# A change to a kernel

A Trainium2 kernel in raw Bass. Each change is traced through the code before it is run; then its result is given, and at the end why.

## The inputs

From the reference program:

~~~python
D_MODEL = 2048
BATCH = 1
SEQ = 256
DEPTH = 1
HEAD_DIM = 128
N_HEADS_FOX = 8
N_HEADS_DIL = 8
DIL_PATTERNS = ((128, 1), (512, 4), (2048, 16))
Q_BLOCK = 128
D_FF = 5632
CONV_WIDTH = 3
EPS = 1e-6
NEG_INF = -1e30
W_FOX = N_HEADS_FOX * HEAD_DIM
W_DIL = N_HEADS_DIL * HEAD_DIM
IN_SPLITS = (W_FOX, W_FOX, W_FOX, N_HEADS_FOX, W_DIL, W_DIL, W_DIL, D_MODEL, D_MODEL)
IN_COLS = sum(IN_SPLITS)
kernel_name = "hybrid_fox_dilated_convffn"
_drawn_inputs = setup_inputs
def setup_inputs(seed: int = 0) -> dict:
    key = jax.random.key(seed)
    ks = jax.random.split(key, 20)
    f32 = jnp.float32
    def nrm(k, shape, scale):
        return jax.random.normal(k, shape, f32) * scale
    return {
        "x": jax.random.normal(ks[0], (BATCH, SEQ, D_MODEL), f32),
        "g_attn": 1.0 + nrm(ks[1], (DEPTH, D_MODEL), 0.02),
        "w_in": nrm(ks[2], (DEPTH, D_MODEL, IN_COLS), D_MODEL ** -0.5),
        "b_forget": 3.0 + nrm(ks[3], (DEPTH, N_HEADS_FOX), 0.5),
        "g_q_fox": 1.0 + nrm(ks[4], (DEPTH, N_HEADS_FOX, HEAD_DIM), 0.02),
        "g_k_fox": 1.0 + nrm(ks[5], (DEPTH, N_HEADS_FOX, HEAD_DIM), 0.02),
        "g_q_dil": 1.0 + nrm(ks[6], (DEPTH, N_HEADS_DIL, HEAD_DIM), 0.02),
        "g_k_dil": 1.0 + nrm(ks[7], (DEPTH, N_HEADS_DIL, HEAD_DIM), 0.02),
        "w_br_fox": nrm(ks[8], (DEPTH, W_FOX, D_MODEL), W_FOX ** -0.5),
        "w_br_dil": nrm(ks[9], (DEPTH, W_DIL, D_MODEL), W_DIL ** -0.5),
        "w_out": nrm(ks[10], (DEPTH, D_MODEL, D_MODEL), D_MODEL ** -0.5),
        "g_ffn": 1.0 + nrm(ks[11], (DEPTH, D_MODEL), 0.02),
        "w_up": nrm(ks[12], (DEPTH, D_MODEL, 2 * D_FF), D_MODEL ** -0.5),
        "w_conv": nrm(ks[13], (DEPTH, CONV_WIDTH, 2 * D_FF), CONV_WIDTH ** -0.5),
        "b_conv": nrm(ks[14], (DEPTH, 2 * D_FF), 0.02),
        "w_down": nrm(ks[15], (DEPTH, D_FF, D_MODEL), D_FF ** -0.5),
    }
def setup_inputs(seed=0):
    import zlib
    import numpy as np
    out = dict(_drawn_inputs(seed))
    spreads = {}
    factors = {'g_attn': 6.108,
     'g_q_fox': 8.0,
     'g_k_fox': 8.0,
     'g_q_dil': 8.0,
     'g_k_dil': 8.0,
     'g_ffn': 3.962,
     'b_conv': 3.969}
    for name, (base, spread) in spreads.items():
        noise = np.random.default_rng([zlib.crc32(name.encode()), seed]).standard_normal(out[name].shape)
        drawn = base * np.exp(spread * noise) if base else spread * noise
        out[name] = __import__('jax').numpy.asarray(drawn.astype(out[name].dtype))
    for name, factor in factors.items():
        out[name] = (out[name] * factor).astype(out[name].dtype)
    return out
~~~

## The kernel

This version passes the check below. Parts that the changes do not touch are left out, as marked.

~~~python
import numpy as np
from contextlib import ExitStack
import concourse.bass as bass
from concourse import mybir
P = 128
SEQ = 256
RT = SEQ // P
DM = 2048
HD = 128
NHEADS = 16
D_FF = 5632
NB = 512
KU = 2
UNIT = KU * NB
UPR = 8
KT = DM // P
RAW_SLOTS = 4
# ... lines 18 to 22 left out
BLOCKS = D_FF // NB
CT = NB // P
RING = 6
QU = 2
HK = KU * QU
# ... lines 28 to 45 left out
    before = 2 * PAIRS if q < QU else 0
# ... lines 47 to 77 left out
GATE_PARTS = ("P3", "P5", "P6")
# ... lines 79 to 104 left out
ROUND_BANKS = ((2, 3), (0, 1), (2, 3))
OUT_BANKS = ((6, 7), (1, 3), (0, 2))
def ffn_units():
# ... lines 108 to 143 left out
    units += [("D", BLOCKS - 2, u) for u in range(LATE - 1, UPR)]
    units += [("D", BLOCKS - 1, u) for u in range(UPR)]
# ... lines 146 to 152 left out
SLOTS = 10
SHIFTED = (14, 15)
def seeded(i):
# ... lines 156 to 161 stand in the diff
    return next((m for m in range(k + 1, len(LOADS)) if slot_of(m) == slot_of(k)), len(LOADS))
def load_count(k):
    before = raw_use(FF_UNIT - 1)[1] if slot_of(k) < RAW_SLOTS else 0
    return before + sum(slot_of(m) == slot_of(k) for m in range(k + 1))
LAST_OWN = ("P5", "P6", "P3", "P1")
# ... lines 167 to 190 left out
def decoder_layer(nc, x, x_t, smalls, consts, w_in, w_fox, w_dil, w_out, w_up, w_down, decay_dram, out):
# ... lines 192 to 200 left out
    w_in_v, w_fox_v, w_dil_v = rows_of(w_in), rows_of(w_fox), rows_of(w_dil)
    w_out_v = rows_of(w_out)
    ctx = ExitStack()
    with ctx:
        def sb(name, shape, dt=f32):
            return ctx.enter_context(nc.sbuf_tensor(name, shape, dt))
        def sem(name):
            return ctx.enter_context(nc.semaphore(name))
        raw = sb("raw", [P, RAW_SLOTS, UNIT])
        raw_x = sb("raw_x", [P, QU, UNIT])
        raw_y = sb("raw_y", [P, QU, UNIT])
        w_hi = sb("w_hi", [P, RING, KU, NB], f32r)
        w_lo = sb("w_lo", [P, RING, KU, NB], f32r)
        act_a = sb("actA", [P, KT * 2 * SEQ], f32r)
        act_b = sb("actB", [P, KT * 2 * SEQ], f32r)
        actA = act_a[:, :].rearrange("p (k s) -> p k s", s=2 * SEQ)
# ... lines 217 to 229 left out
        acc = ctx.enter_context(nc.psum_tensor("acc", [P, 8, 512], f32))
        bank = [acc[:, i, :] for i in range(8)]
# ... lines 232 to 238 left out
        xr = work[:, 4096:8192].rearrange("p (r n) -> p r n", r=RT)
        xt = work[:, 0:4096].rearrange("p (k s) -> p k s", k=KT)
# ... lines 241 to 261 left out
        def gate_part(name, kt):
            if name in GATE_PARTS:
                part = parts_g[:, GATE_PARTS.index(name), kt, :]
                return part[:, 0:P], part[:, P:2 * P]
            if name in ("P1", "P7"):
                part = own[:, ("P1", "P7").index(name), kt, :]
# ... lines 268 to 286 left out
        def last_of(name, k):
            if name in LAST_OWN:
                part = own_more[:, LAST_OWN.index(name), k, :]
# ... lines 290 to 296 left out
        def hidden_of(i):
            return actA[:, 2 * CT:3 * CT, :] if i % 2 else actA[:, 3 * CT:4 * CT, :]
# ... lines 299 to 329 left out
        raw_at = [raw[:, s, :] for s in range(RAW_SLOTS)] + [
# ... lines 331 to 344 left out
        slope = st[:, 64:65]
        lf_keep = st[:, 48:64]
        x_in = [sem(f"x_in{r}") for r in range(RT)]
# ... lines 348 to 354 stand in the diff
        x_loaded = [sem(f"x_loaded{q}") for q in range(QX)]
        y_loaded = [sem(f"y_loaded{q}") for q in range(QX)]
        x_summed = [sem(f"x_summed{q}") for q in range(QX)]
        y_summed = [sem(f"y_summed{q}") for q in range(QX)]
        hi_done, lo_done, used = sem("hi_done"), sem("lo_done"), sem("unit_used")
        sums_x, ms_x, rs_x, rs_x8 = sem("sums_x"), sem("ms_x"), sem("rs_x"), sem("rs_x8")
        h_hi, h_lo, ident_in, pad_done, rs_scaled = (
            sem("h_hi"), sem("h_lo"), sem("ident_in"), sem("pad_done"), sem("rs_scaled"))
# ... lines 363 to 381 left out
        gate_ready, val_ready, tap2, conv_done, silu_done = (
            sem("gate_ready"), sem("val_ready"), sem("tap2"), sem("conv_done"), sem("silu_done"))
# ... lines 384 to 389 left out
        a_ready, a_hi, a_lo, d_added = sem("a_ready"), sem("a_hi"), sem("a_lo"), sem("d_added")
        d_seeded = sem("d_seeded")
# ... lines 392 to 396 left out
        biased, slope_now, warm, row0_done = sem("biased"), sem("slope_now"), sem("warm"), sem("row0_done")
# ... lines 398 to 401 left out
        def _(sp):
            def load(R, u, col):
                n = HEAD_AT[R, u]
                if n == RAW_SLOTS:
                    sp.wait_ge(tile_split, KU)
                elif n > RAW_SLOTS:
                    sp.wait_ge(lo_done, n - RAW_SLOTS)
                s = n % RAW_SLOTS
                sp.dma_start(raw[:, s, :].rearrange("p (k n) -> p k n", k=KU),
                             w_in_v[:, KU * u:KU * u + KU, col:col + NB]).then_inc(w_loaded[s], 16)
# ... lines 412 to 450 left out
            def load_unit(unit):
# ... lines 452 to 455 left out
                elif unit[0] == "D":
# ... lines 457 to 461 left out
                sp.dma_start(to, src).then_inc(w_loaded[s], 16)
            for u in range(UPR):
                k = slice(KU * u, KU * u + KU)
                if u == 0:
                    sp.dma_start(raw[:, 0, 0:NB], w_in_v[:, 0, 0:NB]).then_inc(first_tile, 16)
                    sp.dma_start(xt[:, k, :], x_t[:, k, :]).then_inc(xt_in[0], 16)
# ... lines 468 to 478 stand in the diff
                if u == 3:
                    sp.dma_start(xr[:, 1, :], x_rows[:, 1, :]).then_inc(x_in[1], 16)
            sp.dma_start(smalls_sb[:, S_WC:S_N], smalls[:, S_WC:S_N]).then_inc(smalls_in, 16)
            for u in range(UPR):
                load(2, u, 2048)
# ... lines 484 to 487 left out
            for k in range(RAW_SLOTS):
                sp.wait_ge(lo_done, GATE_UNIT - RAW_SLOTS + k)
                load_gate(k)
            for n, unit in enumerate(GATES, GATE_UNIT):
                if unit[0] != "H":
                    k = GATE_LOAD_AT[unit] + RAW_SLOTS
                    sp.wait_ge(lo_done, n)
# ... lines 495 to 501 left out
                if name == "P5":
                    sp.wait_ge(lo_done, n)
# ... lines 504 to 527 left out
            for n, unit in enumerate(FFN, FF_UNIT):
# ... lines 529 to 535 left out
                if unit == ("S", 1, "P6", 0):
                    sp.wait_ge(lo_done, n)
                    for k in SHIFTED:
                        load_unit(LOADS[next_in_slot(k)])
                if name == "P5":
                    sp.wait_ge(lo_done, n)
                    load_b21(i, q)
                elif name == "P2" and i + 1 < BLOCKS:
                    if fourth_by_transfer(i, q):
                        sp.wait_ge(lo_done, n)
# ... lines 546 to 554 left out
                elif name == "P4" and i + 1 < BLOCKS:
                    sp.wait_ge(lo_done, n)
# ... lines 557 to 559 left out
                        load_b22(FULL, QU)
                    elif i == WHOLE - 1 and q == QX - 2:
                        sp.wait_ge(more_lo, LAST_AT["P5"])
                        load_b22(WHOLE, QX - 1)
# ... lines 564 to 569 stand in the diff
        @block.tensor
        def _(pe):
            def rows_unit(n, act, kts, banks, first, last, row0=None, onto_seed=False):
                pe.wait_ge(lo_done, n)
                s = n % RING
                for r in range(RT):
                    for k, kt in enumerate(kts):
                        a_h = act[:, kt, r * P:(r + 1) * P]
                        a_l = act[:, kt, SEQ + r * P:SEQ + (r + 1) * P]
                        o = banks[r][:, :]
                        nc.tensor.matmul(o, lhsT=a_h, rhs=w_hi[:, s, k, :], start=first and k == 0, stop=False,
                                         skip_group_check=onto_seed)
                        nc.tensor.matmul(o, lhsT=a_h, rhs=w_lo[:, s, k, :], start=False, stop=False,
                                         skip_group_check=onto_seed)
                        mm = nc.tensor.matmul(o, lhsT=a_l, rhs=w_hi[:, s, k, :], start=False,
                                              stop=last and k == KU - 1, skip_group_check=onto_seed)
                    if row0 is not None and r == 0:
                        mm.then_inc(row0, 1)
                mm.then_inc(used, 1)
            def plain_unit(n, act, kts, o0, o1, u0_wait, rows=(0, 1)):
                pe.wait_ge(lo_done, n)
                s = n % RING
                for r in rows:
# ... lines 593 to 595 left out
                    for k, kt in enumerate(kts):
                        a_h = act[:, kt, r * P:(r + 1) * P]
                        a_l = act[:, kt, SEQ + r * P:SEQ + (r + 1) * P]
# ... lines 599 to 602 left out
                        mm = nc.tensor.matmul(o, lhsT=a_l, rhs=w_hi[:, s, k, :], start=False,
# ... lines 604 to 606 left out
            def product_unit(n, name, q, o, first, last):
                pe.wait_ge(lo_done, n)
                s = n % RING
                for k in range(KU):
                    if q == QX - 1:
                        a_h, a_l = last_of(name, k)
                    else:
                        part = part_of(name)[:, KU * q + k, :] if q < QU else more_of(name)[:, k, :]
                        a_h, a_l = part[:, 0:P], part[:, P:2 * P]
# ... lines 616 to 619 left out
                    mm = nc.tensor.matmul(o, lhsT=a_l, rhs=w_hi[:, s, k, :], start=False, stop=last and k == KU - 1,
                                          skip_group_check=True)
                mm.then_inc(used, 1)
            def transpose_block(src, banks, ready):
                for b in range(2):
                    for j in range(2):
                        for r in range(RT):
                            t = nc.tensor.matmul(banks[b][:, j * SEQ + r * P:j * SEQ + (r + 1) * P],
                                                 lhsT=src(r, (2 * b + j) * P), rhs=ident, is_transpose=True,
                                                 start=j == 0 and r == 0, stop=j == 1 and r == RT - 1)
                    t.then_inc(ready, 1)
            def transpose_heads(nth, half):
# ... lines 632 to 634 left out
                for j in range(2):
                    for r in range(RT):
# ... lines 637 to 650 left out
            def attend_values(h, v0, v1):
                pe.wait_ge(pt_copied, h + 1)
                if not (isinstance(h, int) and h == 0):
                    pe.wait_ge(o_lo, h)
                nc.tensor.matmul(bank[6][:, 0:SEQ], lhsT=v0, rhs=prob_t[:, 0:2 * P], start=True, stop=False)
                nc.tensor.matmul(bank[6][:, P:SEQ], lhsT=v1, rhs=prob_t[:, 2 * P:3 * P],
# ... lines 657 to 683 stand in the diff
                    nc.tensor.matmul(bank[7][:, :], lhsT=actB[:, KT - 1, 0:P], rhs=actB[:, KT - 1, :], start=True,
                                     stop=True)
            pe.wait_ge(warm_data, 1)
            keep_warm(WARM_UP)
            turned = {14: (0, 0), 15: (0, 1), 20: (1, 0), 22: (1, 1)}
            for slot, (R, u) in enumerate(HEAD_UNITS):
                banks = [bank[b] for b in ROUND_BANKS[R]]
                if R == 2 and u == 0:
# ... lines 692 to 699 stand in the diff
                    rows_unit(slot, actA, (KU * u, KU * u + 1), banks, u == 0, u == UPR - 1)
                if slot in turned:
                    transpose_heads(turned[slot][0], turned[slot][1])
                if slot == 15:
                    pe.wait_ge(wf_split, 2)
                    pe.wait_ge(pad_done, 1)
                    for kt in range(KT):
                        mm = nc.tensor.matmul(bank[6][:, :], lhsT=wf[:, 16 * kt:16 * kt + P],
                                              rhs=actA[:, kt, :], start=kt == 0, stop=kt == KT - 1)
                    mm.then_inc(fa_ready, 1)
# ... lines 710 to 716 left out
                if slot == 17:
                    pe.wait_ge(fa_out, 1)
                    for r in range(RT):
                        for n in range(2):
                            col = SEQ * n + r * P
                            mm = nc.tensor.matmul(bank[5][:, 8 * r:8 * r + 8], lhsT=fa_t[:, col:col + P],
                                                  rhs=smalls_sb[0:16, S_SEL:S_SEL + 8],
                                                  start=n == 0, stop=n == 1)
                    mm.then_inc(fa_rows, 1)
            def gate_product(n, c, name, q):
# ... lines 727 to 747 left out
                for k in range(KU):
                    kt = KU * q + k
                    a_h, a_l = gate_part(name, kt)
# ... lines 751 to 755 left out
                    mm = nc.tensor.matmul(o, lhsT=a_l, rhs=w_hi[:, s, k, :], start=False, stop=kt == HK - 1,
                                          skip_group_check=True)
                mm.then_inc(used, 1)
            def gate_plain(n, c, side, j):
# ... lines 760 to 767 left out
                for r, o in enumerate((bank[second_bank], bank[0]) if side else (bank[first_bank], bank[3])):
                    if side and r and j == 0:
                        pe.wait_ge(g_u0, c + 1)
                    for k in range(KU):
                        kt = 2 * HK + KU * j + k
                        a_h = actA[:, kt, r * P:(r + 1) * P]
                        a_l = actA[:, kt, SEQ + r * P:SEQ + (r + 1) * P]
# ... lines 775 to 778 left out
                        mm = nc.tensor.matmul(o, lhsT=a_l, rhs=w_hi[:, s, k, :], start=False, stop=kt == KT - 1,
# ... lines 780 to 856 left out
            for c in range(3):
                banks = [bank[b] for b in OUT_BANKS[c]]
# ... lines 859 to 920 left out
            def plain_up(n, i, side, j, rows=(0, 1)):
                if i == 0 and side == 1 and j % 2 == 0:
                    pe.wait_ge(plain_lo, j // 2 + 1)
                kt = KU * (2 * quarters(i) + j)
                o0, o1 = (bank[1], bank[0]) if side else (bank[2], bank[3])
                act = actA if kt < 3 * CT else actB
# ... lines 927 to 933 stand in the diff
                if u == 0:
                    pe.wait_ge(a_lo, i + 1)
                if u % 2 == 0:
                    if i == BLOCKS - 2 and c == 2:
                        pe.wait_ge(c12_done, BLOCKS)
# ... lines 939 to 956 stand in the diff
                    if unit == ("D", BLOCKS - 2, LATE - 1):
                        turn_val(BLOCKS - 1)
                    elif unit[2] == LATE and unit[1] < BLOCKS - 2:
# ... lines 960 to 969 left out
                if unit[0] == "O":
                    u = unit[2]
                    rows_unit(n, actA, (KU * u, KU * u + 1), bank[6:8], u == 0, u == UPR - 1)
# ... lines 973 to 986 left out
        def _(act):
            def high(n):
# ... lines 989 to 1105 left out
            def last_high(name):
# ... lines 1107 to 1110 left out
                if name == "P7":
                    act.wait_ge(used, AT["U", FULL, 0, 0] + 1)
                nc.scalar.activation(last_half(name, 0), fp32_last[name], ACT.Copy,
# ... lines 1114 to 1117 left out
            def scaled_high(u):
                act.wait_ge(xt_in[u], 16)
                for kt in (KU * u, KU * u + 1):
                    nc.scalar.activation(actA[:, kt, 0:SEQ], xt[:, kt, :], ACT.Copy,
                                         scale=smalls_sb[:, S_GATT + kt:S_GATT + kt + 1]).then_inc(h_hi, 1)
            def first_high(kt):
                act.wait_ge((first_tile, w_loaded[0])[kt], 16)
                nc.scalar.activation(w_hi[:, 0, kt, :], raw[:, 0, kt * NB:(kt + 1) * NB], ACT.Copy)\
                    .then_inc(tile_high, 1)
# ... lines 1127 to 1130 left out
            act.wait_ge(second_tile, 16)
            nc.scalar.activation(w_hi[:, 1, 0, :], raw[:, 1, 0:NB], ACT.Copy).then_inc(tile_high, 1)
            act.wait_ge(w_loaded[1], 16)
            nc.scalar.activation(w_hi[:, 1, 1, :], raw[:, 1, NB:2 * NB], ACT.Copy).then_inc(hi_done, 1)
# ... lines 1135 to 1141 stand in the diff
                if u == 3:
                    act.dma_start(smalls_sb[:, 0:S_GATT], smalls[:, 0:S_GATT]).then_inc(ident_in, 16)
                    act.dma_start(smalls_sb[:, S_GFFN:S_WC], smalls[:, S_GFFN:S_WC]).then_inc(ident_in, 16)
            turned = {11: (0, 0), 12: (0, 1), 20: (1, 0), 22: (1, 1)}
            def turned_copy(g, which, half):
# ... lines 1147 to 1149 left out
                for jj in range(2):
                    head = 2 * half + jj
                    col = S_GQK + 4 * nth + head
                    t = nc.scalar.activation(dst[:, head, :], bank[7][:, jj * SEQ:(jj + 1) * SEQ],
                                             ACT.Copy, scale=smalls_sb[:, col:col + 1])
                t.then_inc(qkt_done, 1)
            def values_out(g, banks):
                for r in range(RT):
                    t = nc.scalar.activation(v_of(g)[:, r, :], banks[r], ACT.Copy, scale=xrs[:, r:r + 1])
                t.then_inc(act_evac, 1)
            for slot in range(3 * UPR):
                high(slot + RING)
# ... lines 1162 to 1167 left out
                if slot in (8, 15, 23):
                    R = (8, 15, 23).index(slot)
                    banks = [bank[b] for b in ROUND_BANKS[R]]
# ... lines 1171 to 1359 left out
            def running_sum(n, unit):
# ... lines 1361 to 1381 left out
                elif unit == ("S", i, "P2", QX - 1) and i >= WHOLE:
                    act.wait_ge(used, n + 1)
                    act.wait_ge(val_ready, i)
                    nc.scalar.activation(val[0], bank[2][:, :], ACT.Copy, scale=xrs2[:, 0:1]).then_inc(c11_done, 1)
                elif unit == ("U", i, 0, plain_units(i) - 1):
                    act.wait_ge(used, n + 1)
                    if i:
                        act.wait_ge(val_ready, i)
                    nc.scalar.activation(val[0], bank[2][:, :], ACT.Copy, scale=xrs2[:, 0:1]).then_inc(c11_done, 1)
                elif unit == ("U", i, 1, plain_units(i) - 1):
                    act.wait_ge(used, n + 1)
                    if i == 0:
                        act.wait_ge(rs_x, 2)
                    nc.scalar.activation(gate[1], bank[0][:, :], ACT.Copy, scale=xrs2[:, 1:2]).then_inc(u1_copied, 1)
            def seed_down(i, c):
# ... lines 1397 to 1399 left out
                else:
                    act.wait_ge(d_added, 8 * i + 2 * c)
                nc.scalar.activation(acc[:, 5:7, :], xr[:, :, c * NB:(c + 1) * NB], ACT.Copy).then_inc(d_seeded, 1)
            def down_out(n, unit):
                kind, i = unit[0], unit[1]
                if kind != "D" or unit[2] % 2 == 0:
                    return
                c = unit[2] // 2
                if seeded(i):
                    act.wait_ge(used, n + 1)
                    nc.scalar.activation(xr[:, :, c * NB:(c + 1) * NB], acc[:, 5:7, :], ACT.Copy).then_inc(d_added, RT)
# ... lines 1411 to 1416 stand in the diff
                if unit == ("U", 1, 1, 0):
                    seed_down(0, 0)
                if unit == ("S", 0, "P5", QU - 1):
# ... lines 1420 to 1425 left out
                if unit == ("S", 1, "P6", 1):
                    high(n - 1 + RING)
                if unit != ("S", 1, "P6", 0):
                    high(n + RING)
# ... lines 1430 to 1434 left out
                if unit[0] == "D":
                    if unit == ("D", BLOCKS - 2, LATE - 1):
                        newest_tap(BLOCKS - 1, 1)
                    elif unit == ("D", BLOCKS - 2, LATE):
# ... lines 1439 to 1491 left out
        def _(dve):
            def low(n):
                if n >= UNITS:
                    return
                if GATE_UNIT <= n < BR_UNIT and GATES[n - GATE_UNIT][0] == "H":
                    _, c, name, q = GATES[n - GATE_UNIT]
                    src = raw_x[:, q, :] if name in ("P1", "P5", "P2") else raw_y[:, q, :]
                elif n < FF_UNIT:
                    src = raw[:, raw_use(n)[0], :]
                elif FFN[n - FF_UNIT][0] != "S":
                    src = raw_at[slot_of(LOAD_AT[FFN[n - FF_UNIT]])]
                else:
                    _, i, name, q = FFN[n - FF_UNIT]
                    src = (x_at if name in ("P1", "P5", "P2") else y_at)[q]
                dve.wait_ge(hi_done, n)
                nc.vector.tensor_tensor(w_lo[:, n % RING, :, :], src.rearrange("p (k n) -> p k n", k=KU),
                                        w_hi[:, n % RING, :, :].bitcast(f32), ALU.subtract).then_inc(lo_done, 1)
                if (GATE_UNIT <= n < BR_UNIT and GATES[n - GATE_UNIT][2] == "P2"
                        or n >= FF_UNIT and FFN[n - FF_UNIT][2] == "P2" and not fourth_by_transfer(i, q)):
                    dve.wait_ge(lo_done, n)
                    nc.vector.tensor_tensor(y_at[q], y_at[q], x_at[q], ALU.add).then_inc(y_added[q], 1)
                elif (n >= FF_UNIT and FFN[n - FF_UNIT][2] == "P7"
                      or GATE_UNIT <= n < BR_UNIT and GATES[n - GATE_UNIT][2] == "P7"):
                    dve.wait_ge(lo_done, n)
                    nc.vector.tensor_tensor(y_at[q], y_at[q], x_at[q], ALU.add).then_inc(y_added[q], 1)
# ... lines 1517 to 1562 left out
            def part_low(name):
                dve.wait_ge(part_hi, PART_AT[name])
                hi, lo, part = part_of(name)[:, :, 0:P].bitcast(f32), part_of(name)[:, :, P:2 * P], fp32_part[name]
# ... lines 1566 to 1576 left out
            def more_low(name):
                dve.wait_ge(more_hi, PART_AT[name])
                hi, lo, part = more_of(name)[:, :, 0:P].bitcast(f32), more_of(name)[:, :, P:2 * P], fp32_more[name]
# ... lines 1580 to 1594 left out
            def last_low(name):
                dve.wait_ge(more_hi, LAST_AT[name])
                hi, lo, part = last_half(name, 0).bitcast(f32), last_half(name, 1), fp32_last[name]
# ... lines 1598 to 1602 left out
            def make_last():
# ... lines 1604 to 1610 left out
                nc.vector.tensor_tensor(n4, e12, n2, ALU.subtract).then_inc(more_made, 1)
            def make_sums():
                n1, n2, s3, n4 = (fp32_part[name] for name in ("P5", "P6", "P7", "P3"))
                dve.wait_ge(x2t_done, 8)
                nc.vector.tensor_tensor(n1, a21, a22, ALU.subtract).then_inc(part_made, 1)
                dve.wait_ge(part_made, 1)
                nc.vector.tensor_tensor(n2, a11, n1, ALU.subtract).then_inc(part_made, 1)
                nc.vector.tensor_tensor(s3, a11, a21, ALU.subtract).then_inc(part_made, 1)
                dve.wait_ge(part_made, 3)
                nc.vector.tensor_tensor(n4, a12, n2, ALU.subtract).then_inc(part_made, 1)
            def scaled_lows(u):
                for kt in (KU * u, KU * u + 1):
                    dve.wait_ge(h_hi, kt + 1)
                    scaled_low((actA[:, kt, SEQ:2 * SEQ], actA[:, kt, 0:SEQ]), kt, xt[:, kt, :], S_GATT, h_lo)
            def first_low(kt):
                dve.wait_ge(tile_high, kt + 1)
                nc.vector.tensor_tensor(w_lo[:, 0, kt, :], raw[:, 0, kt * NB:(kt + 1) * NB],
                                        w_hi[:, 0, kt, :].bitcast(f32), ALU.subtract).then_inc(tile_split, 1)
# ... lines 1629 to 1632 left out
            dve.wait_ge(tile_high, KU + 1)
            nc.vector.tensor_tensor(w_lo[:, 1, 0, :], raw[:, 1, 0:NB], w_hi[:, 1, 0, :].bitcast(f32),
                                    ALU.subtract).then_inc(tile_split, 1)
            dve.wait_ge(hi_done, 1)
            nc.vector.tensor_tensor(w_lo[:, 1, 1, :], raw[:, 1, NB:2 * NB], w_hi[:, 1, 1, :].bitcast(f32),
                                    ALU.subtract).then_inc(lo_done, 1)
# ... lines 1639 to 1645 stand in the diff
            def normalise(nth, rows):
                dve.wait_ge(rs_ready, nth + 1)
                nc.vector.tensor_tensor(rs8x, rs8, xrs8, ALU.mult).then_inc(rs_scaled, 1)
                dve.wait_ge(rs_scaled, nth + 1)
                for r in range(RT):
# ... lines 1651 to 1655 left out
            def whole(m, at, r):
                nc.vector.tensor_tensor(h_of[m], gate_quarter(at, r, 0).bitcast(f32),
                                        gate_quarter(at, r, 1).bitcast(f32), ALU.add).then_inc(h_made, 1)
            def quarters(slot):
                x11, x21, x22, x12 = h_of
                if slot == 8:
                    dve.wait_ge(h_hi, KT)
                    dve.wait_ge(h_lo, KT)
# ... lines 1664 to 1670 left out
                elif slot == 12:
                    dve.wait_ge(h_made, 4)
                    nc.vector.tensor_tensor(x22, x21, x22, ALU.subtract).then_inc(h_made, 1)
# ... lines 1674 to 1682 left out
                elif slot in (18, 19, 20):
                    name, part, n_hi = {18: ("P5", x22, 1), 19: ("P6", x11, 2), 20: ("P3", x12, 3)}[slot]
# ... lines 1685 to 1796 left out
            def fox_part(c):
                dve.wait_ge(used, BR_UNIT + 4 * c + 4)
                dve.wait_ge(g_sig, 2 * c + 2)
                for r in range(RT):
                    part = ga[:, r, c * NB:(c + 1) * NB]
                    t = nc.vector.tensor_tensor(part, bank[br_banks(c)[r]], part, ALU.mult)
                t.then_inc(fox_merged, 1)
            def dil_part(c):
                dve.wait_ge(used, BR_UNIT + 16 + 4 * c + 4)
                for r in range(RT):
                    part = gb[:, r, c * NB:(c + 1) * NB]
# ... lines 1808 to 1836 left out
            def add_x2(n, c, banks):
                dve.wait_ge(used, n + 1)
                for r in range(RT):
                    part = xr[:, r, c * NB:(c + 1) * NB]
# ... lines 1841 to 1859 left out
            def x2_norm():
                dve.wait_ge(x2_sq, 8)
                nc.vector.tensor_reduce(out=xss, in_=ssp.rearrange("p (r c) -> p r c", r=RT), axis=AX.X,
                                        op=ALU.add).then_inc(sums_x, 1)
                dve.wait_ge(sums_x, 3)
                nc.vector.tensor_scalar(xms, xss, 1.0 / DM, EPS, ALU.mult, ALU.add).then_inc(ms_x, 1)
            def older_tap(i, side, tap):
# ... lines 1867 to 1873 left out
                for j in range(CT):
                    t = nc.vector.scalar_tensor_tensor(
                        out=conv[:, j, lag:SEQ], in0=bank[(4, 7)[j // 2]][:, (j % 2) * SEQ:(j % 2 + 1) * SEQ - lag],
                        scalar=smalls_sb[:, S_WC + 88 * tap + ct + j:S_WC + 88 * tap + ct + j + 1],
                        in1=conv[:, j, lag:SEQ], op0=ALU.mult, op1=ALU.add)
                t.then_inc(tap1 if tap else conv_done, 1)
            def hidden(i):
                dve.wait_ge(silu_done, i + 1)
                dve.wait_ge(conv_done, 2 * i + 2)
                nc.vector.tensor_tensor(silu, conv, silu, ALU.mult).then_inc(a_ready, 1)
            def hidden_low(i):
                dve.wait_ge(a_hi, i + 1)
                nc.vector.tensor_tensor(hidden_of(i)[:, :, SEQ:2 * SEQ], silu, hidden_of(i)[:, :, 0:SEQ].bitcast(f32),
# ... lines 1887 to 1893 stand in the diff
                if row0:
                    dve.wait_ge(row0_done, 1)
# ... lines 1896 to 1905 stand in the diff
            def empty_banks(n, unit):
                kind, i = unit[0], unit[1]
                if kind == "D" and unit[2] % 2 == 1:
                    if not seeded(i):
# ... lines 1910 to 1913 left out
                elif unit == ("D", i, 0) and WHOLE <= i + 1 < BLOCKS:
                    dve.wait_ge(u0_copied, i + 2)
                    result(bank[1][:, :], xrs2[:, 0:1], gate[0], c12_done)
                elif unit == ("S", i, "P4", QX - 1) and i >= WHOLE:
                    dve.wait_ge(used, n + 1)
                    dve.wait_ge(v_copied, i + 1)
                    result(bank[3][:, :], xrs2[:, 1:2], val[1], c21_done)
                elif unit == ("D", i, 0) and 0 < i + 1 < FULL:
                    dve.wait_ge(u1_copied, i + 2)
                    result(bank[3][:, :], nrs2[:, 1:2], gate[1], c22_done)
                elif unit == ("U", i, 1, plain_units(i) - 1):
                    dve.wait_ge(used, n + 1)
# ... lines 1926 to 1932 left out
                elif unit == ("U", 0, 0, 2) or unit == ("U", i, 0, plain_units(i) - 1) and i:
                    dve.wait_ge(used, AT["U", i, 0, plain_units(i) - 1] + 1)
# ... lines 1935 to 2101 left out
        at = slice(n * P, (n + 1) * P)
# ... lines 2103 to 2107 left out
def kernel(x, g_attn, w_in, b_forget, g_q_fox, g_k_fox, g_q_dil, g_k_dil, w_br_fox, w_br_dil, w_out, g_ffn,
# ... lines 2109 to 2125 left out
    x_t = np.ascontiguousarray(np.asarray(x)[0].T.reshape(KT, P, SEQ).transpose(1, 0, 2))
# ... lines 2127 to 2141 left out
~~~

## The check

Each version is built for the chip and then run in the instruction-level simulator with its race detector on. The run must end, and the outputs must be finite and agree with the reference within bounds. A version can fail by a data race, a semaphore race, a deadlock, NaN or inf, wrong values, a read of memory that it has not written, or a refusal by the build. The simulator fills memory that was never written with NaN and refuses most reads of bytes that still belong to an earlier tile.

## Change 1, to the kernel above

~~~diff
--- before.py
+++ after.py
@@ -156,6 +156,7 @@
     return 0 <= i < BLOCKS - 2
 def seeds_before(i, c):
     return 4 * i + c
+LAST_SEED = 4 * (BLOCKS - 2) + 1
 def slot_of(k):
     return FIRST_SLOTS[k % len(FIRST_SLOTS)]
 def next_in_slot(k):
@@ -348,7 +349,7 @@
         xt_in = [sem(f"xt_in{u}") for u in range(UPR)]
         smalls_in, consts_in, wf_in, x_again, out_done = (
             sem("smalls_in"), sem("consts_in"), sem("wf_in"), sem("x_again"), sem("out_done"))
-        second_tile = sem("second_tile")
+        second_tile, third_tile = sem("second_tile"), sem("third_tile")
         first_tile, gains_in, tile_high, tile_split, warm_data = (
             sem("first_tile"), sem("gains_in"), sem("tile_high"), sem("tile_split"), sem("warm_data"))
         w_loaded = {s: sem(f"w_loaded{s}") for s in range(SLOTS) if s < RAW_SLOTS or s in FIRST_SLOTS}
@@ -468,11 +469,14 @@
                     sp.dma_start(raw[:, 0, NB:2 * NB], w_in_v[:, 1, 0:NB]).then_inc(w_loaded[0], 16)
                     sp.dma_start(raw[:, 1, 0:NB], w_in_v[:, 0, 1024:1024 + NB]).then_inc(second_tile, 16)
                     sp.dma_start(raw[:, 1, NB:2 * NB], w_in_v[:, 1, 1024:1024 + NB]).then_inc(w_loaded[1], 16)
+                elif u == 1:
+                    sp.dma_start(xt[:, k, :], x_t[:, k, :]).then_inc(xt_in[u], 16)
+                    sp.dma_start(raw[:, 2, 0:NB], w_in_v[:, 2, 0:NB]).then_inc(third_tile, 16)
+                    sp.dma_start(raw[:, 2, NB:2 * NB], w_in_v[:, 3, 0:NB]).then_inc(w_loaded[2], 16)
+                    load(1, 1, 1024)
                 else:
                     sp.dma_start(xt[:, k, :], x_t[:, k, :]).then_inc(xt_in[u], 16)
                     load(0, u, 0)
-                    if u == 1:
-                        load(1, 1, 1024)
             sp.dma_start(xr[:, 0, :], x_rows[:, 0, :]).then_inc(x_in[0], 16)
             for u in range(2, UPR):
                 load(1, u, 1024)
@@ -564,6 +568,8 @@
             for c in range(4):
                 for r in range(RT):
                     sp.wait_ge(d_added, 8 * (BLOCKS - 1) + 2 * c + r + 1)
+                    if c == 3 and r == 1:
+                        sp.wait_ge(d_seeded, LAST_SEED + 1)
                     sp.dma_start(out_rows[:, r, c * NB:(c + 1) * NB], xr[:, r, c * NB:(c + 1) * NB])\
                         .then_inc(out_done, 16)
             sp.wait_ge(out_done, 16 * 4 * RT)
@@ -657,27 +663,33 @@
                                  start=False, stop=True).then_inc(o_ready, 1)
             def first_unit(banks):
                 for kt in range(KU):
-                    pe.wait_ge(tile_split, kt + 1)
+                    pe.wait_ge(tile_high, kt + 1)
+                    pe.wait_ge(h_hi, kt + 1)
+                    for r in range(RT):
+                        a_h = actA[:, kt, r * P:(r + 1) * P]
+                        nc.tensor.matmul(banks[r][:, :], lhsT=a_h, rhs=w_hi[:, 0, kt, :], start=kt == 0, stop=False)
+                        if r == 0:
+                            pe.wait_ge(tile_split, kt + 1)
+                        nc.tensor.matmul(banks[r][:, :], lhsT=a_h, rhs=w_lo[:, 0, kt, :], start=False, stop=False)
+                    pe.wait_ge(h_lo, kt + 1)
+                    for r in range(RT):
+                        a_l = actA[:, kt, SEQ + r * P:SEQ + (r + 1) * P]
+                        mm = nc.tensor.matmul(banks[r][:, :], lhsT=a_l, rhs=w_hi[:, 0, kt, :], start=False, stop=False)
+                mm.then_inc(used, 1)
+            def halves_unit(n, u, banks):
+                for k in range(KU):
+                    if k == 0:
+                        pe.wait_ge(tile_split, KU + n)
+                    else:
+                        pe.wait_ge(lo_done, n)
+                    kt = KU * u + k
                     pe.wait_ge(h_lo, kt + 1)
                     for r in range(RT):
                         a_h = actA[:, kt, r * P:(r + 1) * P]
                         a_l = actA[:, kt, SEQ + r * P:SEQ + (r + 1) * P]
-                        nc.tensor.matmul(banks[r][:, :], lhsT=a_h, rhs=w_hi[:, 0, kt, :], start=kt == 0, stop=False)
-                        nc.tensor.matmul(banks[r][:, :], lhsT=a_h, rhs=w_lo[:, 0, kt, :], start=False, stop=False)
-                        mm = nc.tensor.matmul(banks[r][:, :], lhsT=a_l, rhs=w_hi[:, 0, kt, :], start=False, stop=False)
-                mm.then_inc(used, 1)
-            def second_unit(banks):
-                for kt in range(KU):
-                    if kt == 0:
-                        pe.wait_ge(tile_split, KU + 1)
-                    else:
-                        pe.wait_ge(lo_done, 1)
-                    for r in range(RT):
-                        a_h = actA[:, kt, r * P:(r + 1) * P]
-                        a_l = actA[:, kt, SEQ + r * P:SEQ + (r + 1) * P]
-                        nc.tensor.matmul(banks[r][:, :], lhsT=a_h, rhs=w_hi[:, 1, kt, :], start=kt == 0, stop=False)
-                        nc.tensor.matmul(banks[r][:, :], lhsT=a_h, rhs=w_lo[:, 1, kt, :], start=False, stop=False)
-                        mm = nc.tensor.matmul(banks[r][:, :], lhsT=a_l, rhs=w_hi[:, 1, kt, :], start=False, stop=False)
+                        nc.tensor.matmul(banks[r][:, :], lhsT=a_h, rhs=w_hi[:, n, k, :], start=kt == 0, stop=False)
+                        nc.tensor.matmul(banks[r][:, :], lhsT=a_h, rhs=w_lo[:, n, k, :], start=False, stop=False)
+                        mm = nc.tensor.matmul(banks[r][:, :], lhsT=a_l, rhs=w_hi[:, n, k, :], start=False, stop=False)
                 mm.then_inc(used, 1)
             def keep_warm(count):
                 for _ in range(count):
@@ -692,8 +704,8 @@
                     pe.wait_ge(qn_done, 1)
                 if slot == 0:
                     first_unit(banks)
-                elif slot == 1:
-                    second_unit(banks)
+                elif slot < 3:
+                    halves_unit(slot, u, banks)
                 else:
                     if R == 0:
                         pe.wait_ge(h_lo, KU * u + 2)
@@ -927,7 +939,7 @@
                 plain_unit(n, act, (kt, kt + 1), o0[:, :], o1[:, :], i + 1 if side and j == 0 else 0, rows)
             def down_pair(i, c):
                 at = 4 * (i - BLOCKS + 2) + c
-                pairs = {2: (0, 1), 3: (2, 3), 4: (5, 6), 5: (0, 1), 6: (2, 3), 7: (4, 7)}.get(at, (5, 6))
+                pairs = {2: (0, 1), 3: (2, 3), 4: (4, 7), 5: (0, 1), 6: (2, 3)}.get(at, (5, 6))
                 return bank[pairs[0]], bank[pairs[1]]
             def down_unit(n, i, u):
                 c = u // 2
@@ -939,18 +951,21 @@
                         pe.wait_ge(u1_copied, BLOCKS)
                     elif i == BLOCKS - 2 and c == 3:
                         pe.wait_ge(c21_done, BLOCKS)
+                    elif i == BLOCKS - 1 and c == 0:
+                        pe.wait_ge(conv_done, 2 * BLOCKS)
                     elif i == BLOCKS - 1 and c < 3:
                         pe.wait_ge(d_added, 8 * i - 4 + 2 * c)
                     elif i == BLOCKS - 1:
-                        pe.wait_ge(conv_done, 2 * BLOCKS)
+                        pe.wait_ge(d_seeded, LAST_SEED)
                     elif seeded(i):
                         pe.wait_ge(d_seeded, seeds_before(i, c) + 1)
                     elif i or c:
                         pe.wait_ge(d_added, 8 * i + 2 * c)
                 last = i == BLOCKS - 1 and u == UPR - 1
                 k = KU * (u % 2)
-                rows_unit(n, hidden_of(i), (k, k + 1), down_pair(i, c), u % 2 == 0 and not seeded(i), u % 2 == 1,
-                          row0_done if last else None, seeded(i))
+                onto_seed = seeded(i) or i == BLOCKS - 1 and c == 3
+                rows_unit(n, hidden_of(i), (k, k + 1), down_pair(i, c), u % 2 == 0 and not onto_seed, u % 2 == 1,
+                          row0_done if last else None, onto_seed)
             for n, unit in enumerate(FFN, FF_UNIT):
                 if unit[0] == "D":
                     down_unit(n, unit[1], unit[2])
@@ -1135,7 +1150,10 @@
             for u in range(1, UPR - 2):
                 scaled_high(u)
                 if u == 1:
-                    high(2)
+                    act.wait_ge(third_tile, 16)
+                    nc.scalar.activation(w_hi[:, 2, 0, :], raw[:, 2, 0:NB], ACT.Copy).then_inc(tile_high, 1)
+                    act.wait_ge(w_loaded[2], 16)
+                    nc.scalar.activation(w_hi[:, 2, 1, :], raw[:, 2, NB:2 * NB], ACT.Copy).then_inc(hi_done, 1)
                     high(3)
                 elif u < 4:
                     high(u + 2)
@@ -1411,6 +1429,13 @@
                 following = (i, c + 1) if c < 3 else (i + 1, 0)
                 if seeded(following[0]):
                     seed_down(*following)
+                elif unit == ("D", BLOCKS - 1, 1):
+                    act.wait_ge(d_added, 8 * (BLOCKS - 1))
+                    nc.scalar.activation(acc[:, 5:7, :], xr[:, :, 3 * NB:4 * NB], ACT.Copy).then_inc(d_seeded, 1)
+                elif unit == ("D", BLOCKS - 1, UPR - 1):
+                    act.wait_ge(used, n + 1)
+                    nc.scalar.activation(xr[:, 1, 3 * NB:3 * NB + SEQ], bank[6][:, 0:SEQ], ACT.Copy)\
+                        .then_inc(d_seeded, 1)
             for n, unit in enumerate(FFN, FF_UNIT):
                 running_sum(n, unit)
                 down_out(n, unit)
@@ -1639,7 +1664,12 @@
             for u in range(1, UPR - 2):
                 scaled_lows(u)
                 if u == 1:
-                    low(2)
+                    dve.wait_ge(tile_high, KU + 2)
+                    nc.vector.tensor_tensor(w_lo[:, 2, 0, :], raw[:, 2, 0:NB], w_hi[:, 2, 0, :].bitcast(f32),
+                                            ALU.subtract).then_inc(tile_split, 1)
+                    dve.wait_ge(hi_done, 2)
+                    nc.vector.tensor_tensor(w_lo[:, 2, 1, :], raw[:, 2, NB:2 * NB], w_hi[:, 2, 1, :].bitcast(f32),
+                                            ALU.subtract).then_inc(lo_done, 1)
                     low(3)
                 elif u < 4:
                     low(u + 2)
@@ -1887,7 +1917,7 @@
                                         ALU.subtract).then_inc(a_lo, 1)
             def down_banks(i, c):
                 at = 4 * (i - BLOCKS + 2) + c
-                pairs = {2: (0, 1), 3: (2, 3), 4: (5, 6), 5: (0, 1), 6: (2, 3), 7: (4, 7)}.get(at, (5, 6))
+                pairs = {2: (0, 1), 3: (2, 3), 4: (4, 7), 5: (0, 1), 6: (2, 3)}.get(at, (5, 6))
                 return bank[pairs[0]], bank[pairs[1]]
             def add_down(n, i, c):
                 row0 = i == BLOCKS - 1 and c == 3
@@ -1896,10 +1926,15 @@
                 else:
                     dve.wait_ge(used, n + 1)
                 for r in range(RT):
+                    part = xr[:, r, c * NB:(c + 1) * NB]
+                    o = down_banks(i, c)[r]
                     if row0 and r == 1:
                         dve.wait_ge(used, n + 1)
-                    part = xr[:, r, c * NB:(c + 1) * NB]
-                    nc.vector.tensor_tensor(part, down_banks(i, c)[r][:, :], part, ALU.add).then_inc(d_added, 1)
+                        nc.vector.tensor_copy(part[:, SEQ:NB], o[:, SEQ:NB]).then_inc(d_added, 1)
+                    elif row0:
+                        nc.vector.tensor_copy(part, o).then_inc(d_added, 1)
+                    else:
+                        nc.vector.tensor_tensor(part, o, part, ALU.add).then_inc(d_added, 1)
             def result(o, scale, part, done):
                 nc.vector.scalar_tensor_tensor(out=part, in0=o, scalar=scale, in1=part, op0=ALU.mult, op1=ALU.add)\
                     .then_inc(done, 1)
~~~

### Trace

1. Hunks in order. BLOCKS = 5632/512 = 11, KU = 2, RT = 2, SEQ = 256, NB = 512.
- `LAST_SEED` = 4·9 + 1 = 37.
- New semaphore `third_tile`.
- SP, u = 1: raw slot 2 is loaded in two halves (`third_tile`, `w_loaded[2]`), then `load(1, 1, 1024)`.
- SP output loop: the store of (c = 3, r = 1) also waits `d_seeded` ≥ 38.
- PE: `first_unit` is reordered; `second_unit` becomes `halves_unit(n, u, banks)`.
- PE: slots 1 and 2 use `halves_unit`.
- `down_pair`: at = 4 moves to banks (4, 7), at = 7 falls to (5, 6).
- `down_unit`: block 10 waits change; (10, 3) accumulates onto a seed.
- ACT: `high(2)` becomes two copies into `w_hi[:, 2]`.
- ACT `down_out`: a seed into `acc[:, 5:7, :]`, and a read of `bank[6][:, 0:SEQ]` into `xr[:, 1, 1536:1792]`.
- DVE: `low(2)` becomes two subtracts into `w_lo[:, 2]`.
- `down_banks`: same map as PE.
- `add_down`: (10, 3) copies instead of adding; row 1 copies only `o[:, SEQ:NB]`.

2. Slot 2 load. The removed `load(0, 1, 0)` had n = `HEAD_AT[0, 1]`; that table is left out. The code around it puts (0,0) in slot 0, column 1024 in slot 1, and `high(2)`, `high(3)` at u = 1, which agrees with n = 2. With n < RAW_SLOTS the load had no wait to lose. `w_in_v[:, 2]` and `[:, 3]` are KU·1 and KU·1 + 1, columns 0:512. `w_loaded[2]` still gains 16 once, so later counts stand.

3. Does a later reader of raw slot 2 see the first half? ACT waits `third_tile` ≥ 16 before its read. DVE reads `raw[:, 2, 0:NB]` after `tile_high` ≥ 4: two from `first_high`, one for slot 1, the fourth for slot 2. KU + 2 = 4 matches. `hi_done` reaches 2 on the second half, `lo_done` reaches 2 likewise. The reload of slot 2 (n = 6) waits `lo_done` ≥ 2, which is incremented by the second DVE subtract; the first subtract precedes it in the strict FIFO queue of DVE and increments `tile_split`, the same pattern as slot 1. No fault shows here.

4. `tile_split` counts: 1, 2 from `first_low`, 3 from slot 1, 4 from slot 2. `halves_unit(1, 0)`: k = 0 waits 3, k = 1 waits `lo_done` ≥ 1, kt = 0, 1, `start=kt == 0` opens the group as before. `halves_unit(2, 1)`: waits 4, then `lo_done` ≥ 2; kt = 2, 3 with `h_lo` ≥ 3, 4; no start, continuing round 0. SP's wait `tile_split` ≥ KU is still met by DVE's second increment. `h_lo` follows `dve.wait_ge(h_hi, kt + 1)`, so `a_h` is covered too.

5. `first_unit`: `w_hi[:, 0, kt]` needs `tile_high` ≥ kt + 1, `a_h` needs `h_hi` ≥ kt + 1, `w_lo` needs `tile_split` ≥ kt + 1, `a_l` needs `h_lo` ≥ kt + 1; each wait precedes its first use. ACT and DVE wait on nothing from PE here, so no cycle forms. Each bank gets one start, at kt = 0, on its first matmul.

6. `d_seeded` count: seeded blocks 0..8 give 36 seeds; the new seed gives 37 = LAST_SEED, the final ACT copy 38 = LAST_SEED + 1. Both waits match. `d_added`: 8 per block, so block 9 ends at 80, and block 10 gives 81..88; SP waits 87 and 88 for c = 3.

7. Bank map now: block 9 uses (5,6), (5,6), (0,1), (2,3); block 10 uses (4,7), (0,1), (2,3), (5,6). (10, 0) waits `conv_done` ≥ 22, the wait that guarded (4, 7) before. The order of the last conv against the D units is left out. `pe.wait_ge(a_lo, 11)` at u = 0 already needs `hidden(10)`, which waits `conv_done` ≥ 22, so the new wait adds no cycle. (10,1) waits 80 − 4 + 2 = 78, freeing (0,1) after (9,2); (10,2) waits 80, freeing (2,3). Both close.

8. New seed at ("D", 10, 1): c = 0, `following` = (10, 1), not seeded, so the branch is reached. `d_added` ≥ 80 means (9,1) has left banks 5 and 6 (76) and (9,3) has updated `xr[:, :, 1536:2048]` (80). PE waits `d_seeded` ≥ 37 before unit u = 6. Does the matmul add onto the seed? The Trainium skill, "PSUM — Partial Sum Buffer", states that ScalarE writes leave the written-bits alone and a matmul without `first_mm` adds where they are set. The last PE writes to banks 5 and 6 shown are (9,1): start, then full 128 × 512 outputs, so all bits are set. Whether hidden code writes these banks in between is left out. On the printed lines the sum is seed plus products.

9. Final drain, row 0. `row0_done` fires after the r = 0 matmuls into bank 5; DVE copies bank 5 while PE writes bank 6. Different banks, and the seed's read of `xr` is ordered before it through `d_seeded` ≥ 37 and PE. Matmuls complete in program order on PE per the same page, so the increment covers the row.

10. Final drain, row 1. `down_banks(10, 3)[1]` is bank 6. DVE runs `dve.wait_ge(used, n + 1)` then `tensor_copy(part[:, SEQ:NB], o[:, SEQ:NB])`, reading bank 6 columns 256:512 on all 128 partitions. ACT at ("D", 10, 7): c = 3, `following` = (11, 0), not seeded, so it runs `act.wait_ge(used, n + 1)` then reads `bank[6][:, 0:SEQ]`, columns 0:256, all partitions. Does anything order the two? ACT waits on no `d_added`; DVE waits on no `d_seeded`. Both are released by the same increment of `used`, from the last matmul. The SP wait on `d_seeded` ≥ 38 orders only the store. The Trainium skill, "PSUM — Partial Sum Buffer", states that two engines on one bank and quadrant collide, a ScalarE read with a VectorE read included, even on disjoint columns, raising `PSUM_COLLISION` and corrupting the reads. The two reads are therefore an unordered pair on bank 6, in all four quadrants: a PSUM bank conflict.

11. Remaining points. The SBUF destinations are disjoint: 1536:1792 from ACT, 1792:2048 from DVE, together the whole part. Both operands are fp32 PSUM to fp32 SBUF, legal for both engines. The store waits on both 88 and 38. No buffer grows.

12. Weighing. The head changes, the counts and the seed close. The one fault shown is step 10: ACT and DVE read bank 6 with no ordering on any schedule. The remaining doubt is whether the detector tracks read against read per bank; the Trainium skill does not say. The forecast is a data race by bank conflict on bank 6 at the last down unit.

Verdict before the run: it fails with a data race (chance of passing: 22 in 100).

### Result

The version failed with a data race.

~~~text
PsumBankConflict: PSUM bank conflict (core 0): Activation READ(acc) and the earlier DVE READ(acc) both use PSUM bank 6, partitions 0-31, and nothing orders them: the earlier instruction is DVE instruction #1334 and engine Activation is only synchronized with DVE instructions through #1328.
Prior Instruction I-13410 : DVE TensorCopy wait:S[unit_used]>=647 out=[dt.float32@work_set+7936:[[8192, 128], [1, 256]]] in=[dt.float32@acc_set+3328:[[4096, 128], [1, 256]]]  update:S[d_added]++1
Current Instruction I-10923 : ACT Activation wait:S[unit_used]>=647 out=[dt.float32@work_set+7680:[[8192, 128], [1, 256]]] in=[dt.float32@acc_set+3072:[[4096, 128], [1, 256]], 0, 1, 0] func=ActivationFunctionType.Copy  update:S[d_seeded]++1
~~~

## Trying a fix

Step 10 found it: DVE #1334 reads `acc_set+3328`, columns 256:512 of bank 6, the Activation reads `acc_set+3072`, columns 0:256, and both wait only for `unit_used` ≥ 647. A repair must order the reads; the ACT copy can wait for row 1's `d_added`.

~~~diff
--- before.py
+++ after.py
@@ -1435,4 +1435,5 @@
                 elif unit == ("D", BLOCKS - 1, UPR - 1):
                     act.wait_ge(used, n + 1)
+                    act.wait_ge(d_added, 8 * BLOCKS)
                     nc.scalar.activation(xr[:, 1, 3 * NB:3 * NB + SEQ], bank[6][:, 0:SEQ], ACT.Copy)\
                         .then_inc(d_seeded, 1)
~~~

Block 10 ends `d_added` at 88 = 8 · `BLOCKS`, and its last increment is attached to the DVE copy from bank 6, so ACT reads that bank only after DVE has finished. DVE waits on `row0_done` and `used` there, never on `d_seeded` 38, so no cycle forms. SP still waits for 88 and 38 before the store. No count changes. The remaining risk is a later fault, such as wrong sums onto the seed in banks 5 and 6, which the first error hid. Chance of passing: 90 in 100.

The patched version passed the check.

The run confirms that ordering the two reads of bank 6 clears the conflict and that the whole version, seed and bank moves included, gives values within bounds; it was not run on a chip. The patch cures the fault. It gives up the overlap of the two row 1 reads, while the split of the columns stays. The word "must" before the patch was too strong: one engine could empty the whole bank, or the two engines could take different 32-partition quadrants of it, which may be read at the same time. The split by quadrants was not run. The `used` wait before it is now implied. No hunk was tested alone.

## Why change 1 failed

The rule that decides is the one of step 10: ordering is owed per bank and quadrant, not per address, and two reads are no exception. By the page named there, a chip is harmed whenever such reads overlap in time (not run).

Before the change DVE alone emptied the banks of (10, 3), so there was no second engine's read to order. The split added a second reader but no semaphore between the two engines.

The trace in hindsight. Step 10 decided it and holds. The result settles the doubt of step 12: the detector counts read against read per bank and quadrant. Steps 2, 7 and 8 rested on left-out lines (`HEAD_AT`, the order of the last conv, other writers of banks 5 and 6). The failing run ended in the conflict, so it says nothing of the values. The patched version keeps the head changes, the bank move and the seed, and it passed with them, which bears out steps 2 to 8 in the simulator.

To carry over. When a change splits the evacuation of one PSUM bank between ScalarE and VectorE by columns, check that a chain of semaphores, direct or through another engine, orders one read after the other: a shared wait on the matmul leaves them unordered, and reads of disjoint columns in one bank and quadrant still collide when they overlap in time. The same holds when either access is a write.
